# A change to a kernel

A Trainium2 kernel in Tile for eight cores. Each change is traced through the code before it is run; then its result is given, and at the end why.

## The inputs

From the reference program:

~~~python
D_MODEL = 1024
BATCH = 1
SEQ = 2048
DEPTH = 2
N_MIXERS = 3
BLOCK = 128
NORM_EPS = 1e-6
SB_HEADS = 16
SB_HEAD_DIM = 64
SB_WIDTH = SB_HEADS * SB_HEAD_DIM
MLA_HEADS = 8
MLA_NOPE_DIM = 128
MLA_ROPE_DIM = 64
MLA_QK_DIM = MLA_NOPE_DIM + MLA_ROPE_DIM
MLA_V_DIM = 128
MLA_Q_RANK = 256
MLA_KV_RANK = 128
MLA_WIDTH = MLA_HEADS * MLA_V_DIM
ROPE_THETA = 10000.0
SWA_HEADS = 16
SWA_KV_HEADS = 4
SWA_GROUP = SWA_HEADS // SWA_KV_HEADS
SWA_HEAD_DIM = 64
SWA_WINDOW = 128
SWA_WIDTH = SWA_HEADS * SWA_HEAD_DIM
kernel_name = 'hybrid_sb_mla_swa_gated_trunk'
_drawn_inputs = setup_float32
def setup_float32(seed: int = 0) -> dict:
    key = jax.random.key(0)
    ks = jax.random.split(key, 24)
    sb_in = 4 * SB_WIDTH
    mla_in = MLA_Q_RANK + MLA_KV_RANK + MLA_ROPE_DIM + MLA_WIDTH
    swa_in = SWA_WIDTH + 2 * SWA_KV_HEADS * SWA_HEAD_DIM + SWA_WIDTH
    return {
        'x': jax.random.normal(ks[0], (BATCH, SEQ, D_MODEL), jnp.float32),
        'l0_norm': _gain(ks[1], D_MODEL),
        'l0_w_in': _dense(ks[2], D_MODEL, sb_in),
        'l0_w_out': _dense(ks[3], SB_WIDTH, D_MODEL),
        'l1_norm': _gain(ks[4], D_MODEL),
        'l1_w_in': _dense(ks[5], D_MODEL, mla_in),
        'l1_q_a_norm': _gain(ks[6], MLA_Q_RANK),
        'l1_w_uq': _dense(ks[7], MLA_Q_RANK, MLA_HEADS * MLA_QK_DIM),
        'l1_kv_a_norm': _gain(ks[8], MLA_KV_RANK),
        'l1_w_ukv': _dense(ks[9], MLA_KV_RANK, MLA_HEADS * (MLA_NOPE_DIM + MLA_V_DIM)),
        'l1_q_head_norm': _gain(ks[10], MLA_QK_DIM),
        'l1_k_head_norm': _gain(ks[11], MLA_QK_DIM),
        'l1_w_out': _dense(ks[12], MLA_WIDTH, D_MODEL),
        'l2_norm': _gain(ks[13], D_MODEL),
        'l2_w_in': _dense(ks[14], D_MODEL, swa_in),
        'l2_q_head_norm': _gain(ks[15], SWA_HEAD_DIM),
        'l2_k_head_norm': _gain(ks[16], SWA_HEAD_DIM),
        'l2_sinks': 0.5 * jax.random.normal(ks[17], (SWA_HEADS,), jnp.float32),
        'l2_w_out': _dense(ks[18], SWA_WIDTH, D_MODEL),
        'l3_norm': _gain(ks[19], D_MODEL),
        'l3_w_in': _dense(ks[20], D_MODEL, sb_in),
        'l3_w_out': _dense(ks[21], SB_WIDTH, D_MODEL),
    }
def setup_float32(seed=0):
    import zlib
    import numpy as np
    out = dict(_drawn_inputs(seed))
    spreads = {}
    factors = {'l0_norm': 4.636,
     'l1_norm': 8.0,
     'l1_q_a_norm': 8.0,
     'l1_kv_a_norm': 8.0,
     'l1_q_head_norm': 8.0,
     'l1_k_head_norm': 8.0}
    for name, (base, spread) in spreads.items():
        noise = np.random.default_rng([zlib.crc32(name.encode()), seed]).standard_normal(out[name].shape)
        drawn = base * np.exp(spread * noise) if base else spread * noise
        out[name] = __import__('jax').numpy.asarray(drawn.astype(out[name].dtype))
    for name, factor in factors.items():
        out[name] = (out[name] * factor).astype(out[name].dtype)
    return out
def setup_inputs():
    return {k: jnp.asarray(v).astype(jnp.bfloat16) for k, v in setup_float32(0).items()}
~~~

## The kernel

This version passes the check below. Parts that the changes do not touch are left out, as marked.

~~~python
import math
import numpy as np
import ml_dtypes
import concourse.bass as bass
from concourse import mybir
AF = mybir.ActivationFunctionType
OP = mybir.AluOpType
AX = mybir.AxisListType
BF = mybir.dt.bfloat16
F16 = mybir.dt.float16
F32 = mybir.dt.float32
I32 = mybir.dt.int32
GROUPS = [list(range(8))]
S = 2048
D = 1024
# ... lines 16 to 22 left out
class _Off:
    def __init__(self, t, lo):
        self.t, self.lo = t, lo
    def __getitem__(self, idx):
        a, b, c = idx
        return self.t[a, b, c.start - self.lo:c.stop - self.lo]
def _consts():
    ident = np.eye(128, dtype=np.float32)
# ... lines 31 to 33 left out
    ones = np.ones((128, 128), np.float32)
    sel = np.zeros((128, 128), np.float32)
    sel[:64] = 1.0
    fold = np.tile(np.eye(64, dtype=np.float32), (2, 2))
    c = np.concatenate([ident, tri, neg8, ones, sel, fold], axis=1)
    half = 32
    inv = (10000.0 ** (-np.arange(half, dtype=np.float32) / half)).astype(np.float32)
    ang = inv[:, None] * np.arange(S, dtype=np.float32)[None, :]
    cos, sin = np.cos(ang), np.sin(ang)
    cs = np.concatenate([cos, cos, -sin, sin], axis=0).astype(np.float32)
    causal = np.where(i[None, :] <= i[:, None], 0.0, -1.0e9).astype(np.float32)
    dif = np.eye(128, dtype=np.float32) - np.eye(128, k=-1, dtype=np.float32)
# ... lines 46 to 60 stand in the diff
    out = outs[0]
# ... lines 62 to 67 stand in the diff
         tc.sbuf_pool(name="act", bufs=1) as act, \
         tc.sbuf_pool(name="wk", bufs=2) as wk, \
# ... lines 70 to 91 stand in the diff
                in_=ins["l0_w_in"][:, bass.ds(pid * 128 + j * 1024, 128)].rearrange("(k p) f -> p k f", p=128))
        identf = cst.tile([128, 128], F32, name="identf")
        c64 = cst.tile([128, 1], F16, name="c64")
        nc.vector.memset(c64[:], 0.5)
        onesf = cst.tile([128, 128], F32, name="onesf")
        nc.gpsimd.memset(onesf[:], 1.0)
        def rstd(dst, ssq, dim, shape, extra=1.0):
            xs = wk.tile(shape, F32, name=f"nx{len(cnt)}", tag=f"nx{shape[1]}", bufs=1)
            t = wk.tile(shape, F32, name=f"nt{len(cnt)}", tag=f"nt{shape[1]}", bufs=1)
            cnt.append(0)
            nc.vector.tensor_scalar(xs[:], ssq, 1.0 / dim, EPS, OP.mult, OP.add)
            nc.vector.tensor_scalar(dst.bitcast(I32), xs[:].bitcast(I32), -0.5, 1597463007.0, OP.mult, OP.add)
            for it in range(2):
                nc.vector.scalar_tensor_tensor(t[:], dst, -0.5, dst, OP.mult, OP.mult)
# ... lines 106 to 111 stand in the diff
        for a in range(2):
            junk = lp.tile([128, D], BF, name=f"junk{a}", tag="L")
            nc.scalar.activation(junk[:], xn[a][:], AF.Square, accum_out=s0[:, a:a + 1])
# ... lines 115 to 129 stand in the diff
        sg = act.tile([128, S], F16, name="sg")
        v = act.tile([128, 16, 128], F16, name="v")
        dv = act.tile([128, 20, 128], F16, name="dv")
# ... lines 133 to 146 stand in the diff
            for n, (j, dst) in enumerate(((0, qT), (1, kT), (3, sg))):
                pp = pm.tile([128, 512], F32, name=f"pj{c}{j}", tag="mm")
                for k in range(8):
                    nc.tensor.matmul(pp[:], w0[:, k, j * 128:(j + 1) * 128], xT[:, :, k, :], start=(k == 0), stop=(k == 7))
                    if k == 3:
                        yield
                nc.vector.tensor_copy(dst[:, cs], pp[:])
                yield
            pv = pm.tile([128, 4, 128], F32, name=f"pv{c}", tag="mm")
            for t in range(4):
                for k in range(8):
                    for e in range(2):
                        nc.tensor.matmul(pv[e * 64:(e + 1) * 64, t, :], xT[:, t * 2 + e, k, :], w0[:, k, 256:384],
                                         start=(k == 0), stop=(k == 7), skip_group_check=True)
                if t == 1:
                    yield
            nc.vector.tensor_copy(v[:, c * 4:c * 4 + 4, :], pv[:])
            yield
            if c == 0:
                nc.gpsimd.memset(v0n[:], 0.0)
                nc.vector.tensor_scalar(v0n[0:1, :], v[0:1, 0, :], -1.0, None, OP.mult)
                pb = pm.tile([128, 128], F32, name="pb", tag="mm")
                nc.tensor.matmul(pb[:], ones, v0n[:], start=True, stop=True)
                nc.vector.tensor_copy(v0b[:], pb[:])
            lo = 4 * c - 1 if c else 0
            for part in range(2 if c else 1):
                if part:
                    pd = pm.tile([128, 128], F32, name=f"pd{c}1", tag="mm")
                    blocks = [4 * c - 1]
                else:
                    pd = pm.tile([128, 4, 128], F32, name=f"pd{c}0", tag="mm")
                    blocks = range(4 * c, 4 * c + 4)
                for b in blocks:
                    dst = pd[:] if part else pd[:, b - 4 * c, :]
                    end = b == 4 * c + 3
                    nc.tensor.matmul(dst, dif, v[:, b, :], start=True, stop=end)
                    if not end:
                        nc.tensor.matmul(dst, nxt, v[:, b + 1, :], start=False, stop=True)
                if part:
                    nc.vector.tensor_copy(dv[:, c * 5 - 1, :], pd[:])
                else:
                    nc.vector.tensor_copy(dv[:, c * 5:c * 5 + 4, :], pd[:])
# ... lines 189 to 194 stand in the diff
                lt = L[c, j]
                for tb in range(max(0, j - 4 * c), 4):
                    for h in range(2):
                        nc.tensor.matmul(C[:, j, tb, h:h + 1], lt[:, h, tb * 128:(tb + 1) * 128], ones[:, 0:1], start=True, stop=True)
            for j in range(4 * c + 3, -1, -1):
                lo = max(0, j - 4 * c) * 128
                ts = slice(c * 512 + lo, (c + 1) * 512)
                z = pz.tile([128, 2, 512], F32, name=f"za{c}_{j}", tag="z")
                for h in range(2):
# ... lines 204 to 210 stand in the diff
                if j >= 4 * c:
                    blk = lt[:, :, lo:lo + 128]
                    nc.gpsimd.affine_select(out=blk, in_=blk, pattern=[[0, 2], [1, 128]], compare_op=OP.is_gt, fill=0.0,
                                            base=0, channel_multiplier=-1)
                L[c, j] = lt
                if j + 2 <= 4 * c + 3:
                    colsum(j + 2)
# ... lines 218 to 224 stand in the diff
                nc.vector.tensor_tensor(cum[:, j + 1, lo:4, :], cum[:, j + 2, lo:4, :], C[:, j + 1, lo:4, :], OP.add)
# ... lines 226 to 240 stand in the diff
                o = po.tile([128, 4, 2, 64], F32, name=f"o{c}_{j}", tag="o")
                jc, ji = j // 4, j % 4
                slot = jc * 5 + (3 if i == 3 else 4 if ji == 3 else ji)
                for tb in range(lo, 4):
                    for h in range(2):
                        nc.tensor.matmul(o[:, tb, h, :], at[:, h, tb * 128:(tb + 1) * 128], dv[:, slot, h * 64:(h + 1) * 64],
                                         start=True, stop=True)
# ... lines 248 to 255 stand in the diff
                z = pz.tile([128, 2, 512], F32, name=f"zb{c}_{j}", tag="z")
                lt = L.pop((c, j))
                for h in range(2):
                    nc.tensor.matmul(z[:, h, lo:512], tri, lt[:, h, lo:512], start=True, stop=True)
                at = wk.tile([128, 2, 512], F16, name=f"at{c}_{j}", tag="at", bufs=3)
                nc.scalar.activation(at[:, :, lo:512], z[:, :, lo:512], AF.Exp)
                if i >= 0:
                    blk = at[:, :, lo:lo + 128]
                    nc.gpsimd.affine_select(out=blk, in_=blk, pattern=[[0, 2], [1, 128]], compare_op=OP.is_gt, fill=0.0,
                                            base=0, channel_multiplier=-1)
# ... lines 266 to 297 stand in the diff
        gqa = cst.tile([128, 2], BF, name="gqa")
        gkva = cst.tile([128, 1], BF, name="gkva")
        g1 = cst.tile([128, 8], BF, name="g1")
        gn = cst.tile([128, 1], F32, name="gn")
        K = {}
        def hold(dst, srct):
            nc.gpsimd.tensor_copy(dst, srct)
        def load_small():
            uq = ins["l1_w_uq"][:, :].rearrange("(k p) f -> p k f", p=128)
            nc.sync.dma_start(out=wq[:, :, 0:192], in_=uq)
            nc.sync.dma_start(out=wq[:, :, 192:224], in_=uq[:, :, 160:192])
# ... lines 309 to 328 left out
            nc.gpsimd.tensor_tensor(gn[:], K["gqn"][:], K["gkn"][:], OP.mult)
            for c in range(2):
                nc.gpsimd.tensor_scalar(csk[:, c, :], csk[:, c, :], K["gkr"][:, 0:1], None, OP.mult)
        def load_wo(dst, name):
            for q in range(4):
                nc.sync.dma_start(out=dst[:, 2 * q:2 * q + 2, :],
                                  in_=ins[name][256 * q:256 * q + 256, :].rearrange("(k p) f -> p k f", p=128))
        def load_w1():
            wi = ins["l1_w_in"][:, :].rearrange("(k p) f -> p k f", p=128)
            nc.sync.dma_start(out=w1[:, :, 0:448], in_=wi[:, :, 0:448])
            nc.sync.dma_start(out=w1[:, :, 448:480], in_=wi[:, :, 416:448])
# ... lines 340 to 357 stand in the diff
                pp = pm.tile([128, 4, 128], F32, name=f"op{C}{m2}", tag="mm")
                for m in range(4):
                    mm = m2 * 4 + m
                    nc.tensor.matmul(pp[:, m, :], xr[:, C, mm * 128:(mm + 1) * 128], ident, start=True, stop=False)
                    for k in range(8):
# ... lines 363 to 371 stand in the diff
            yield
            r1 = wk.tile([128, 128], F32, name=f"r1{C}", tag="r1", bufs=1)
            rstd(r1[:], ps[:], D, [128, 128])
            pay = wk.tile([128, 5, 128], F16, name=f"pay{C}", tag="pay", bufs=1)
            pl = pm.tile([128, 4, 128], F32, name=f"pl{C}", tag="mm")
            for m in range(4):
                for k in range(8):
# ... lines 379 to 388 stand in the diff
            nc.tensor.matmul(ps2[:, 1, :], ones, sq2[:, 2, :], start=True, stop=False)
            nc.tensor.matmul(ps2[:, 1, :], ones, sq2[:, 2, :], start=False, stop=True)
            nc.tensor.matmul(ps2[:, 2, :], sel, sq2[:, 3, :], start=True, stop=True)
            nc.vector.tensor_scalar(pay[:, 4, :], ps2[:, 2, :], 1.0 / 64, None, OP.mult)
            r2 = wk.tile([128, 256], F32, name=f"r2{C}", tag="r2", bufs=1)
            rstd(r2[:], ps2[:, 0:2, :].rearrange("p a b -> p (a b)"), 256, [128, 256])
            for m in range(2):
                nc.vector.scalar_tensor_tensor(pay[:, m, :], lat[:, m, :], gqa[:, m:m + 1], r2[:, 0:128], OP.mult, OP.mult)
            nc.vector.scalar_tensor_tensor(pay[:, 2, :], lat[:, 2, :], gkva[:, 0:1], r2[:, 128:256], OP.mult, OP.mult)
            kc = wk.tile([128, 128], F16, name=f"kc{C}", tag="kc", bufs=1)
            nc.vector.tensor_tensor(kc[:], lat[:, 3, :], csk[:, C, :], OP.mult)
            pk = pm.tile([128, 128], F32, name=f"pk{C}", tag="mm")
            nc.tensor.matmul(pk[:], fold, kc[:], start=True, stop=True)
# ... lines 402 to 418 stand in the diff
            gt = G[C]
# ... lines 420 to 438 stand in the diff
                s1 = wk.tile([128, 512], BF, name=f"s1{c}", tag="th")
                nc.scalar.activation(s1[:], pn[:], AF.Square)
                nc.vector.tensor_scalar(qn[:, cs], pn[:], gn[:, 0:1], None, OP.mult)
                pr = pm.tile([128, 512], F32, name=f"pr{c}", tag="mm")
                for k in range(2):
                    nc.tensor.matmul(pr[:], wq[:, k, 128:256], lat(k), start=(k == 0), stop=(k == 1))
                s2 = wk.tile([128, 512], BF, name=f"s2{c}", tag="sl")
                nc.scalar.activation(s2[:], pr[:], AF.Square)
                nc.vector.scalar_tensor_tensor(qr[:, cs], pr[:], K["gqr"][:, 0:1], csq[:], OP.mult, OP.mult)
                yield
                ps = pm.tile([128, 4], F32, name=f"psq{c}", tag="mm")
# ... lines 450 to 455 left out
                pk = pm.tile([128, 512], F32, name=f"pkn{c}", tag="mm")
                nc.tensor.matmul(pk[:], wkv[:, 0:128], lat(2), start=True, stop=True)
                s3 = wk.tile([128, 512], BF, name=f"s3{c}", tag="th")
                nc.scalar.activation(s3[:], pk[:], AF.Square)
                kt = wk.tile([128, 512], F32, name=f"kt{c}", tag="tmp", bufs=3)
                nc.vector.tensor_copy(kt[:], pk[:])
                ps2 = pm.tile([128, 4], F32, name=f"psk{c}", tag="mm")
# ... lines 463 to 468 left out
                prk = pm.tile([128, 512], F32, name=f"prk{c}", tag="mm")
                for t in range(4):
                    dgk = wk.tile([128, 128], F32, name=f"dgk{c}{t}", tag="dgk")
                    nc.vector.tensor_scalar(dgk[:], identf[:], rkc[:, t:t + 1], None, OP.mult)
                    nc.tensor.matmul(prk[:, t * 128:(t + 1) * 128], onesf[:], dgk[:], start=True, stop=True)
                nc.vector.tensor_tensor(kn[:, cs], kt[:], prk[:], OP.mult)
                nc.vector.tensor_tensor(kr[:, cs].rearrange("p (a b) -> p a b", a=4), lat(3),
                                        prk[:].rearrange("p (a b) -> p a b", a=4), OP.mult)
                yield
                pv = pm.tile([128, 4, 128], F32, name=f"pvm{c}", tag="mm")
                for t in range(4):
# ... lines 480 to 590 stand in the diff
~~~

## The check

Each version is built for the chip and then run in the instruction-level simulator with its race detector on. The run must end, and the outputs must be finite and agree with the reference within bounds. A version can fail by a data race, a semaphore race, a deadlock, NaN or inf, wrong values, a read of memory that it has not written, or a refusal by the build. The simulator fills memory that was never written with NaN and refuses most reads of bytes that still belong to an earlier tile. Tile gives a tile its slot at its first write; tiles of one tag take their slots in the order in which the code first writes them, while other ready work may be reordered; a deadlock over slots is found when the kernel is built. The race detector takes semaphore waits and drains, with what follows from them, as order. Queue order serves between TensorE's matmuls and transposes, except in the row-tile case below; on another engine it does not order a compute instruction's write after an earlier compute instruction's read, whatever the distance. It also counts as data races, when nothing orders them, two engines on one PSUM bank and 32-partition quadrant, reads included; two matmuls from different row tiles of one tiling mode into one bank and quadrant; and two Pool instructions in which different Q7 cores both read or both write the same 16 partitions, the cores being counted from each operand's start partition. A wait on an engine's compute instruction covers its earlier compute instructions. Most reads of SBUF or PSUM bytes last written under another tensor's name are refused, padding included.

## Change 1, to the kernel above

~~~diff
--- before.py
+++ after.py
@@ -46,15 +46,23 @@
     nxt = np.zeros((128, 128), np.float32)
     nxt[0, 127] = -1.0
     return np.concatenate([c, causal, dif, nxt], axis=1).astype(ml_dtypes.bfloat16), cs
-def _mix(main, filler, n):
-    for _ in main:
-        for _ in range(n):
-            if next(filler, StopIteration) is StopIteration:
-                break
-def _run(*gens):
-    for g in gens:
-        for _ in g:
-            pass
+class _Fill:
+    def __init__(self):
+        self.gens = []
+    def add(self, *gens):
+        self.gens.extend(gens)
+    def step(self, n=1):
+        while n and self.gens:
+            try:
+                next(self.gens[0])
+                n -= 1
+            except StopIteration:
+                self.gens.pop(0)
+    def drain(self):
+        self.step(10 ** 9)
+def _space(n):
+    for _ in range(n):
+        yield
 def kernel(tc, ins, outs):
     nc = tc.nc
     x = ins["x"]
@@ -62,6 +70,7 @@
     c_np, cs_np = _consts()
     c_dram = nc.inline_tensor(c_np)
     cs_dram = nc.inline_tensor(cs_np)
+    csh_dram = nc.inline_tensor(cs_np.astype(np.float16))
     pid = nc.sync.partition_id()
     with tc.sbuf_pool(name="cst", bufs=1) as cst, \
          tc.sbuf_pool(name="wp", bufs=1) as wp, \
@@ -70,22 +79,26 @@
          tc.sbuf_pool(name="lp", bufs=13) as lp, \
          tc.psum_pool(name="pz", bufs=2) as pz, \
          tc.psum_pool(name="pm", bufs=2) as pm, \
-         tc.psum_pool(name="po", bufs=2) as po:
+         tc.psum_pool(name="po", bufs=2) as po, \
+         tc.manual_schedule():
+        warm = cst.tile([128, 2], F32, name="warm")
+        nc.vector.memset(warm[:], 0.0)
+        nc.scalar.activation(warm[:, 0:1], warm[:, 1:2], AF.Softplus)
         xn = []
         for a in range(2):
             t = lp.tile([128, D], BF, name=f"xn{a}", tag="L")
             for b in range(2):
                 nc.sync.dma_start(out=t[b * 64:(b + 1) * 64, :], in_=x[0, bass.ds(pid * 64 + (2 * a + b) * 512, 64), :])
             xn.append(t)
-        gbc = wk.tile([128, D], BF, name="gbc", tag="lat", bufs=1)
-        nc.gpsimd.dma_start(gbc[:], ins["l0_norm"][:].partition_broadcast(128))
+        g0 = cst.tile([128, 8], BF, name="g0")
+        nc.sync.dma_start(g0[:], ins["l0_norm"][:].rearrange("(k p) -> p k", p=128))
         cb = cst.tile([128, 9 * 128], BF, name="cb")
         nc.sync.dma_start(cb[:], c_dram[:, :])
         ident, tri, ones, sel, fold = (cb[:, 0:128], cb[:, 128:256], cb[:, 384:512], cb[:, 512:640], cb[:, 640:768])
         causal = cb[:, 768:896]
         dif = cb[:, 896:1024]
         nxt = cb[:, 1024:1152]
-        w0 = wp.tile([128, 8, 512], BF, name="w0")
+        w0 = wp.tile([128, 8, 512], BF, name="w0", tag="w0")
         for j in (0, 1, 3, 2):
             nc.sync.dma_start(
                 out=w0[:, :, j * 128:(j + 1) * 128],
@@ -106,6 +119,14 @@
                 nc.vector.tensor_tensor(t[:], t[:], xs[:], OP.mult)
                 nc.vector.scalar_tensor_tensor(dst, t[:], 1.5, dst, OP.add, OP.mult)
         cnt = []
+        x01 = wp.tile([128, 2, 8, 8, 64], F16, name="x01", tag="x01")
+        x23 = wp.tile([128, 2, 8, 8, 64], F16, name="x23", tag="x23")
+        xc = [x01[:, 0], x01[:, 1], x23[:, 0], x23[:, 1]]
+        def gather_x(c):
+            with tc.collective(replica_groups=GROUPS, shared_outs=[xc[c]], sems=1) as cc:
+                (r,) = cc.sems
+                inc = cc.remote_dma_broadcast_einops(xc[c], xh[:, :, c * 64:(c + 1) * 64], remote_sem=r, repeat="R p k t -> S p R k t")
+                cc.wait_inc(r, inc, acquire=[xc[c]])
         xh = wk.tile([128, 8, 256], F16, name="xh", tag="sq1", bufs=1)
         s0 = wk.tile([128, 2], F32, name="s0", tag="s0", bufs=1)
         r0 = wk.tile([128, 2], F32, name="r0", tag="r0", bufs=1)
@@ -115,15 +136,16 @@
         for a in range(2):
             rstd(r0[:, a:a + 1], s0[:, a:a + 1], D, [128, 1])
             t = lp.tile([128, D], F16, name=f"xs{a}", tag="L")
-            nc.vector.scalar_tensor_tensor(t[:], xn[a][:], r0[:, a:a + 1], gbc[:], OP.mult, OP.mult)
+            nc.vector.tensor_scalar(t[:], xn[a][:], r0[:, a:a + 1], None, OP.mult)
             for q in range(2):
                 pp = pm.tile([128, 4, 128], F32, name=f"xt{a}{q}", tag="mm")
                 for k in range(4):
                     kk = q * 4 + k
                     nc.tensor.matmul(pp[:, k, :], t[:, kk * 128:(kk + 1) * 128], ident, start=True, stop=True)
-                eng = nc.scalar.copy if q else nc.vector.tensor_copy
-                eng(xh[:, q * 4:q * 4 + 4, a * 128:(a + 1) * 128], pp[:])
-        x1 = act.tile([128, 2, 8, 128], F16, name="x1")
+                qs = slice(q * 4, q * 4 + 4)
+                nc.vector.tensor_tensor(xh[:, qs, a * 128:(a + 1) * 128], pp[:], g0[:, qs].unsqueeze(2).to_broadcast([128, 4, 128]), OP.mult)
+            gather_x(2 * a)
+            gather_x(2 * a + 1)
         x1g = wk.tile([128, 8, 128], F16, name="x1g", bufs=1)
         qT = act.tile([128, S], F16, name="qT")
         kT = act.tile([128, S], F16, name="kT")
@@ -133,14 +155,6 @@
         v0n = act.tile([128, 128], F16, name="v0n")
         v0b = act.tile([128, 128], F32, name="v0b")
         og = act.tile([128, S], F16, name="og")
-        xc = {}
-        def gather_x(c):
-            dst = wp.tile([128, 8, 8, 64], F16, name=f"xc{c}", tag="xc", bufs=2)
-            with tc.collective(replica_groups=GROUPS, shared_outs=[dst[:]], sems=1) as cc:
-                (r,) = cc.sems
-                inc = cc.remote_dma_broadcast_einops(dst[:], xh[:, :, c * 64:(c + 1) * 64], remote_sem=r, repeat="R p k t -> S p R k t")
-                cc.wait_inc(r, inc, acquire=[dst[:]])
-            xc[c] = dst
         def proj0(c):
             cs = slice(c * 512, (c + 1) * 512)
             xT = xc[c]
@@ -189,6 +203,9 @@
             yield
         L = {}
         W = {}
+        A = {}
+        TH = {}
+        OA = {}
         def phase_a(c):
             C = po.tile([128, 16, 4, 2], F32, name=f"C{c}", tag="o")
             def colsum(j):
@@ -204,7 +221,7 @@
                     hp = slice(h * 64, h * 64 + 64)
                     nc.tensor.matmul(z[:, h, lo:512], kT[hp, j * 128:(j + 1) * 128], qT[hp, ts], start=True, stop=True)
                 if lo:
-                    lt = _Off(lp.tile([128, 2, 512 - lo], F16, name=f"L{c}_{j}", tag=f"L{lo}", bufs=1), lo)
+                    lt = _Off(lp.tile([128, 2, 512 - lo], F16, name=f"L{c}_{j}", tag=f"L{lo}", bufs=2), lo)
                 else:
                     lt = lp.tile([128, 2, 512], F16, name=f"L{c}_{j}", tag="L")
                 nc.scalar.activation(lt[:, :, lo:512], z[:, :, lo:512], AF.Softplus, scale=0.125)
@@ -218,7 +235,7 @@
                 yield
             colsum(1)
             colsum(0)
-            cum = wk.tile([128, 17, 4, 2], F32, name=f"cum{c}", tag="cum", bufs=1)
+            cum = wk.tile([128, 17, 4, 2], F32, name=f"cum{c}", tag="cum", bufs=2)
             nc.gpsimd.memset(cum[:, 0:4 * c + 5], 0.0)
             for j in range(4 * c + 2, -2, -1):
                 lo = max(0, j + 1 - 4 * c)
@@ -226,15 +243,16 @@
             W[c] = cum
             yield
         def phase_b(c):
-            cs = slice(c * 512, (c + 1) * 512)
-            w = wk.tile([128, 17, 4, 2], F32, name=f"w{c}", tag="w", bufs=1)
-            acc = wk.tile([128, 4, 2, 64], F32, name=f"acc{c}", tag="acc", bufs=1)
+            w = wk.tile([128, 17, 4, 2], F32, name=f"w{c}", tag="w", bufs=2)
+            acc = [wk.tile([128, 4, 2, 64], F32, name=f"acc{c}{e}", tag=f"acc{e}", bufs=1) for e in range(2)]
+            A[c] = acc
             pend = []
             def setup():
+                nc.gpsimd.memset(acc[1][:], 0.0)
                 nc.scalar.activation(w[:, 0:4 * c + 5], W[c][:, 0:4 * c + 5], AF.Exp, scale=-1.0)
-                nc.vector.tensor_tensor(acc[:], v0b[:].rearrange("p (h d) -> p h d", h=2).unsqueeze(1).to_broadcast([128, 4, 2, 64]),
+                nc.vector.tensor_tensor(acc[0][:], v0b[:].rearrange("p (h d) -> p h d", h=2).unsqueeze(1).to_broadcast([128, 4, 2, 64]),
                                         w[:, 0].unsqueeze(3).to_broadcast([128, 4, 2, 64]), OP.mult)
-                nc.vector.tensor_tensor(acc[:], acc[:], v[:, 4 * c:4 * c + 4, :].rearrange("p t (h d) -> p t h d", h=2), OP.add)
+                nc.vector.tensor_tensor(acc[0][:], acc[0][:], v[:, 4 * c:4 * c + 4, :].rearrange("p t (h d) -> p t h d", h=2), OP.add)
             def av(j, at):
                 i = j - 4 * c
                 lo = max(0, i)
@@ -248,8 +266,8 @@
                 tmp = wk.tile([128, 4, 2, 64], F32, name=f"tm{c}_{j}", tag="tmp", bufs=3)
                 nc.vector.tensor_tensor(tmp[:, lo:4], o[:, lo:4], w[:, j + 1, lo:4, :].unsqueeze(3).to_broadcast([128, 4 - lo, 2, 64]),
                                         OP.mult)
-                eng = nc.vector if j % 3 == 2 else nc.gpsimd
-                eng.tensor_tensor(acc[:, lo:4], acc[:, lo:4], tmp[:, lo:4], OP.add)
+                e = 0 if j % 3 == 2 or j == 0 else 1
+                (nc.vector, nc.gpsimd)[e].tensor_tensor(acc[e][:, lo:4], acc[e][:, lo:4], tmp[:, lo:4], OP.add)
             for j in range(4 * c + 3, -1, -1):
                 i = j - 4 * c
                 lo = max(0, i) * 128
@@ -266,32 +284,44 @@
                 if j == 4 * c + 3:
                     setup()
                 pend.append((j, at))
-                if len(pend) > 1:
+                if len(pend) > 2:
                     av(*pend.pop(0))
                 yield
             av(*pend.pop(0))
             th = wk.tile([128, 512], F16, name=f"th{c}", tag="th")
-            nc.scalar.activation(th[:], sg[:, cs], AF.Tanh, scale=0.5)
+            nc.scalar.activation(th[:], sg[:, c * 512:(c + 1) * 512], AF.Tanh, scale=0.5)
+            TH[c] = th
+            yield
+            av(*pend.pop(0))
+        def finish_b(c):
+            cs = slice(c * 512, (c + 1) * 512)
+            acc = A[c]
             sl = wk.tile([128, 512], F16, name=f"sl{c}", tag="sl")
-            nc.vector.scalar_tensor_tensor(sl[:], th[:], 1.0, sg[:, cs], OP.add, OP.mult)
-            ah = wk.tile([128, 4, 128], F16, name=f"ah{c}", tag="ah", bufs=1)
-            nc.vector.tensor_copy(ah[:], acc[:].rearrange("p t h d -> p t (h d)"))
-            ot = po.tile([128, 4, 128], F32, name=f"ot{c}", tag="o")
+            nc.vector.scalar_tensor_tensor(sl[:], TH[c][:], 1.0, sg[:, cs], OP.add, OP.mult)
+            yield
+            ah = wk.tile([128, 4, 128], F16, name=f"ah{c}", tag="ah", bufs=2)
+            nc.vector.tensor_tensor(ah[:], acc[0][:].rearrange("p t h d -> p t (h d)"), acc[1][:].rearrange("p t h d -> p t (h d)"), OP.add)
+            yield
+            ot = pm.tile([128, 4, 128], F32, name=f"ot{c}", tag="mm")
             for t in range(4):
                 nc.tensor.matmul(ot[:, t, :], ah[:, t, :], ident, start=True, stop=True)
             nc.vector.scalar_tensor_tensor(og[:, cs], ot[:].rearrange("p t f -> p (t f)"), 0.5, sl[:], OP.mult, OP.mult)
-            yield
-        def exchange(name, src, dt=F16, rearrange=None, repeat=None, shape=None, bufs=1):
-            dst = wp.tile(shape, dt, name=name, tag="xc", bufs=2) if name[:2] in ("ya", "la") else \
-                act.tile(shape, dt, name=name, tag="x" + {"ob": "oa"}.get(name[:2], name[:2]), bufs=bufs)
-            with tc.collective(replica_groups=GROUPS, shared_outs=[dst[:]], sems=1) as cc:
+            if c % 2:
+                C = c // 2
+                OA[C] = exchange(f"oa{C}", og[:, C * 1024:(C + 1) * 1024].rearrange("p (s f) -> p s f", s=8),
+                                 rearrange="R p S f -> S p R f", shape=[128, 8, 128])
+            yield
+        def exchange(name, src, dt=F16, rearrange=None, repeat=None, shape=None, dst=None, tag=None, bufs=1):
+            if dst is None:
+                dst = wp.tile(shape, dt, name=name, tag=tag or "x" + name[:2], bufs=bufs)[:]
+            with tc.collective(replica_groups=GROUPS, shared_outs=[dst], sems=1) as cc:
                 (r,) = cc.sems
-                inc = cc.remote_dma_broadcast_einops(dst[:], src, remote_sem=r, rearrange=rearrange, repeat=repeat)
-                cc.wait_inc(r, inc, acquire=[dst[:]])
+                inc = cc.remote_dma_broadcast_einops(dst, src, remote_sem=r, rearrange=rearrange, repeat=repeat)
+                cc.wait_inc(r, inc, acquire=[dst])
             return dst
         wq = wp.tile([128, 2, 256], BF, name="wq")
         wkv = wp.tile([128, 256], BF, name="wkv")
-        w1 = wp.tile([128, 8, 1536], BF, name="w1")
+        w1 = wp.tile([128, 8, 1536], BF, name="w1", tag="w1")
         xr = act.tile([128, 2, D], BF, name="xr")
         wo0 = wp.tile([128, 8, D], BF, name="wo0", tag="wo")
         csk = cst.tile([128, 2, 128], F32, name="csk")
@@ -340,18 +370,19 @@
             nc.sync.dma_start(out=w1[:, :, 480:512], in_=wi[:, :, 384:416])
             for q in range(4):
                 nc.sync.dma_start(out=w1[:, :, 512 + 256 * q:768 + 256 * q], in_=wi[:, :, 448 + 256 * q:704 + 256 * q])
-        qn = act.tile([128, S], F16, name="qn")
-        qr = act.tile([128, S], F16, name="qr")
-        kn = act.tile([128, S], F16, name="kn")
-        kr = act.tile([128, S], F16, name="kr")
-        vm = act.tile([128, 16, 128], F16, name="vm")
         gm = og
         X = {}
         G = {}
+        def late_tiles():
+            nonlocal x1, vm, qn, qr, kn, kr
+            t = wp.tile([128, 4096], F16, name="late", tag="w0")
+            x1 = t[:, 0:2048].rearrange("p (c m t) -> p c m t", c=2, m=8)
+            vm = t[:, 2048:4096].rearrange("p (b f) -> p b f", b=16)
+            t = wp.tile([128, 4, 2048], F16, name="qk", tag="x23")
+            qn, qr, kn, kr = (t[:, i] for i in range(4))
+        x1 = vm = qn = qr = kn = kr = None
         def mla_in(C):
-            oa = exchange(f"oa{C}", og[:, C * 1024:(C + 1) * 1024].rearrange("p (s f) -> p s f", s=8),
-                          rearrange="R p S f -> S p R f", shape=[128, 8, 128])
-            yield
+            oa = OA[C]
             sq = wk.tile([128, 8, 128], BF, name=f"sq1{C}", tag="sq1", bufs=1)
             for m2 in range(2):
                 ms = slice(m2 * 4, m2 * 4 + 4)
@@ -363,9 +394,12 @@
                         nc.tensor.matmul(pp[:, m, :], wo0[:, k, mm * 128:(mm + 1) * 128], oa[:, k, :], start=False, stop=(k == 7))
                     if m % 2:
                         yield
-                nc.vector.tensor_copy(x1[:, C, ms, :], pp[:])
-                nc.gpsimd.tensor_tensor(x1g[:, ms], x1[:, C, ms], g1[:, ms].unsqueeze(2).to_broadcast([128, 4, 128]), OP.mult)
-                nc.vector.tensor_tensor(sq[:, ms], x1[:, C, ms], x1[:, C, ms], OP.mult)
+                (nc.scalar.copy if C else nc.vector.tensor_copy)(x1[:, C, ms, :], pp[:])
+                nc.vector.tensor_tensor(x1g[:, ms], pp[:], g1[:, ms].unsqueeze(2).to_broadcast([128, 4, 128]), OP.mult)
+                if C:
+                    nc.scalar.activation(sq[:, ms], pp[:], AF.Square)
+                else:
+                    nc.gpsimd.tensor_tensor(sq[:, ms], x1[:, C, ms], x1[:, C, ms], OP.mult)
             ps = pm.tile([128, 128], F32, name=f"ssq1{C}", tag="mm")
             for k in range(8):
                 nc.tensor.matmul(ps[:], ones, sq[:, k, :], start=(k == 0), stop=(k == 7))
@@ -379,10 +413,22 @@
                     nc.tensor.matmul(pl[:, m, :], w1[:, k, m * 128:(m + 1) * 128], x1g[:, k, :], start=(k == 0), stop=(k == 7))
                 if m % 2:
                     yield
+            gt = wk.tile([128, 8, 128], F16, name=f"gt{C}", tag="sq1", bufs=1)
+            def gates(m2):
+                pg = pm.tile([128, 4, 128], F32, name=f"pg{C}{m2}", tag="mm")
+                for m in range(4):
+                    mm = m2 * 4 + m
+                    for k in range(8):
+                        nc.tensor.matmul(pg[:, m, :], w1[:, k, 512 + mm * 128:512 + (mm + 1) * 128], x1g[:, k, :],
+                                         start=(k == 0), stop=(k == 7))
+                    if m % 2:
+                        yield
+                nc.vector.tensor_tensor(gt[:, m2 * 4:m2 * 4 + 4, :], pg[:], r1[:].unsqueeze(1).to_broadcast([128, 4, 128]), OP.mult)
             lat = wk.tile([128, 4, 128], F32, name=f"lat{C}", tag="lat", bufs=1)
             nc.vector.tensor_tensor(lat[:], pl[:], r1[:].unsqueeze(1).to_broadcast([128, 4, 128]), OP.mult)
             sq2 = wk.tile([128, 4, 128], BF, name=f"sq2{C}", tag="sq2", bufs=1)
             nc.vector.tensor_tensor(sq2[:], lat[:], lat[:], OP.mult)
+            yield from gates(0)
             ps2 = pm.tile([128, 3, 128], F32, name=f"ssq2{C}", tag="mm")
             nc.tensor.matmul(ps2[:, 0, :], ones, sq2[:, 0, :], start=True, stop=False)
             nc.tensor.matmul(ps2[:, 0, :], ones, sq2[:, 1, :], start=False, stop=True)
@@ -402,17 +448,7 @@
             nc.vector.tensor_copy(pay[:, 3, :], pk[:])
             X[C] = exchange(f"la{C}", pay[:], repeat="R p f t -> S p R f t", shape=[128, 8, 5, 128])
             yield
-            gt = wk.tile([128, 8, 128], F16, name=f"gt{C}", tag="sq1", bufs=1)
-            for m2 in range(2):
-                pg = pm.tile([128, 4, 128], F32, name=f"pg{C}{m2}", tag="mm")
-                for m in range(4):
-                    mm = m2 * 4 + m
-                    for k in range(8):
-                        nc.tensor.matmul(pg[:, m, :], w1[:, k, 512 + mm * 128:512 + (mm + 1) * 128], x1g[:, k, :],
-                                         start=(k == 0), stop=(k == 7))
-                    if m % 2:
-                        yield
-                nc.vector.tensor_tensor(gt[:, m2 * 4:m2 * 4 + 4, :], pg[:], r1[:].unsqueeze(1).to_broadcast([128, 4, 128]), OP.mult)
+            yield from gates(1)
             G[C] = gt
             yield
         def mla_gate(C):
@@ -420,19 +456,23 @@
             tt = wk.tile([128, 8, 128], F16, name=f"tt{C}", tag="lat", bufs=1)
             nc.scalar.activation(tt[:], gt[:], AF.Tanh, scale=0.5)
             nc.vector.scalar_tensor_tensor(gt[:], tt[:], 1.0, gt[:], OP.add, OP.mult)
-            G[C] = exchange(f"ga{C}", gt[:], rearrange="R p S f -> S p R f", shape=[128, 8, 128])
+            G[C] = exchange(f"ga{C}", gt[:], rearrange="R p S f -> S p R f", shape=[128, 8, 128], bufs=2)
         sc = 1.0 / math.sqrt(192.0)
         rqc = act.tile([128, 16], F32, name="rqc")
         def mla_up(C):
             la = X[C]
+            cq = []
+            for n in range(2):
+                t = wk.tile([128, 512], F16, name=f"csq{C}{n}", tag="csq", bufs=2)
+                nc.sync.dma_start(t[:], csh_dram[:, (2 * C + n) * 512:(2 * C + n + 1) * 512])
+                cq.append(t)
             for n in range(2):
                 rs = slice(n * 4, n * 4 + 4)
                 c = C * 2 + n
                 cs = slice(c * 512, (c + 1) * 512)
                 def lat(f):
                     return la[:, rs, f, :]
-                csq = wk.tile([128, 512], F32, name=f"csq{c}", tag="csq", bufs=1)
-                nc.sync.dma_start(csq[:], cs_dram[:, cs])
+                csq = cq[n]
                 pn = pm.tile([128, 512], F32, name=f"pn{c}", tag="mm")
                 for k in range(2):
                     nc.tensor.matmul(pn[:], wq[:, k, 0:128], lat(k), start=(k == 0), stop=(k == 1))
@@ -480,111 +520,159 @@
                     nc.tensor.matmul(pv[:, t, :], la[:, n * 4 + t, 2, :], wkv[:, 128:256], start=True, stop=True)
                 nc.vector.tensor_copy(vm[:, c * 4:c * 4 + 4, :], pv[:])
                 yield
-        def mla_attn(tb):
-            ga = G[tb // 8]
+        P = {}
+        def attn_s(tb, u):
             n = (tb + 1) * 128
             ts = slice(tb * 128, (tb + 1) * 128)
-            nt = (n + 1023) // 1024
-            zs = []
-            mx = wk.tile([128, 2], F32, name=f"mx{tb}", tag="mx")
-            for u in range(nt):
-                w = min(1024, n - u * 1024)
+            w = min(1024, n - u * 1024)
+            if u == 0:
+                P[tb] = (wk.tile([128, 2], F32, name=f"nm{tb}", tag="nm", bufs=3), wk.tile([128, 2], F32, name=f"sm{tb}", tag="sm", bufs=3), [])
+            nm, sm, p = P[tb]
+            if n <= 512:
+                z = pm.tile([128, 512], F32, name=f"s{tb}_{u}", tag="mm")
+            else:
                 z = pz.tile([128, 1024], F32, name=f"s{tb}_{u}", tag="z")
-                for b in range(0, w, 512):
-                    e = min(512, w - b)
-                    ks = slice(u * 1024 + b, u * 1024 + b + e)
-                    last = u * 1024 + b + e == n
-                    nc.tensor.matmul(z[:, b:b + e], qn[:, ts], kn[:, ks], start=True, stop=False)
-                    nc.tensor.matmul(z[:, b:b + e], qr[:, ts], kr[:, ks], start=False, stop=not last)
-                    if last:
-                        nc.tensor.matmul(z[:, b + e - 128:b + e], ident, causal, start=False, stop=True)
-                nc.vector.reduce_max(mx[:, u:u + 1], z[:, 0:w], axis=AX.X)
-                zs.append((z, w))
-            nm = wk.tile([128, 1], F32, name=f"nm{tb}", tag="nm")
+            for b in range(0, w, 512):
+                e = min(512, w - b)
+                ks = slice(u * 1024 + b, u * 1024 + b + e)
+                last = u * 1024 + b + e == n
+                nc.tensor.matmul(z[:, b:b + e], qn[:, ts], kn[:, ks], start=True, stop=False)
+                nc.tensor.matmul(z[:, b:b + e], qr[:, ts], kr[:, ks], start=False, stop=not last)
+                if last:
+                    nc.tensor.matmul(z[:, b + e - 128:b + e], ident, causal, start=False, stop=True)
+            mx = wk.tile([128, 1], F32, name=f"mx{tb}{u}", tag="mx")
+            nc.vector.reduce_max(mx[:], z[:, 0:w], axis=AX.X)
+            nc.vector.tensor_scalar(nm[:, u:u + 1], mx[:], rqc[:, tb:tb + 1], -1.0, OP.mult, OP.mult)
+            pu = lp.tile([128, 1024], F16, name=f"p{tb}_{u}", tag="L")
+            p.append(pu)
+            nc.scalar.activation(pu[:, 0:w], z[:, 0:w], AF.Exp, bias=nm[:, u:u + 1], scale=rqc[:, tb:tb + 1],
+                                 accum_out=sm[:, u:u + 1])
+        def attn_n(tb):
+            nm, sm, p = P[tb]
+            nt = len(p)
+            rs = wk.tile([128, 2], F32, name=f"rs{tb}", tag="rs")
+            dg = [wk.tile([128, 128], F16, name=f"dg{tb}{u}", tag="dg", bufs=4) for u in range(nt)]
             if nt == 2:
-                nc.vector.tensor_tensor(mx[:, 0:1], mx[:, 0:1], mx[:, 1:2], OP.max)
-            nc.vector.tensor_scalar(nm[:], mx[:, 0:1], rqc[:, tb:tb + 1], -1.0, OP.mult, OP.mult)
-            p = [lp.tile([128, 1024], F16, name=f"p{tb}_{u}", tag="L") for u in range(nt)]
-            sm = wk.tile([128, 2], F32, name=f"sm{tb}", tag="sm")
-            for u, (z, w) in enumerate(zs):
-                nc.scalar.activation(p[u][:, 0:w], z[:, 0:w], AF.Exp, bias=nm[:, 0:1], scale=rqc[:, tb:tb + 1],
-                                     accum_out=sm[:, u:u + 1])
-            rs = wk.tile([128, 1], F32, name=f"rs{tb}", tag="rs")
-            if nt == 2:
-                nc.vector.tensor_tensor(rs[:], sm[:, 0:1], sm[:, 1:2], OP.add)
-                nc.vector.reciprocal(rs[:], rs[:])
+                nt_ = wk.tile([128, 1], F32, name=f"nn{tb}", tag="nn")
+                f = wk.tile([128, 2], F32, name=f"f{tb}", tag="f")
+                nc.vector.tensor_tensor(nt_[:], nm[:, 0:1], nm[:, 1:2], OP.min)
+                nc.scalar.activation(f[:], nm[:], AF.Exp, bias=nt_[:, 0:1], scale=-1.0)
+                nc.vector.tensor_tensor(sm[:], sm[:], f[:], OP.mult)
+                nc.vector.tensor_tensor(rs[:, 0:1], sm[:, 0:1], sm[:, 1:2], OP.add)
+                nc.vector.reciprocal(rs[:, 0:1], rs[:, 0:1])
+                for u in range(2):
+                    nc.vector.tensor_scalar(dg[u][:], ident, f[:, u:u + 1], rs[:, 0:1], OP.mult, OP.mult)
             else:
-                nc.vector.reciprocal(rs[:], sm[:, 0:1])
-            dg = wk.tile([128, 128], F16, name=f"dg{tb}", tag="dg")
-            nc.vector.tensor_scalar(dg[:], ident, rs[:, 0:1], None, OP.mult)
+                nc.vector.reciprocal(rs[:, 0:1], sm[:, 0:1])
+                nc.vector.tensor_scalar(dg[0][:], ident, rs[:, 0:1], None, OP.mult)
+            P[tb] = (p, dg)
+        def attn_av(tb):
+            p, dg = P.pop(tb)
+            nt = len(p)
+            ga = G[tb // 8]
+            ts = slice(tb * 128, (tb + 1) * 128)
             pt = [lp.tile([128, 8, 128], F16, name=f"pt{tb}_{u}", tag="L") for u in range(nt)]
             nb = tb + 1
+            o = po.tile([128, 128], F32, name=f"om{tb}", tag="o")
+            def av(b0):
+                for b in range(b0, min(nb, b0 + 4)):
+                    nc.tensor.matmul(o[:], vm[:, b, :], pt[b // 8][:, b % 8, :], start=(b == 0), stop=(b == nb - 1))
             for b0 in range(0, nb, 4):
                 b1 = min(nb, b0 + 4)
                 pp = pm.tile([128, 4, 128], F32, name=f"tp{tb}_{b0}", tag="mm")
                 for b in range(b0, b1):
-                    nc.tensor.matmul(pp[:, b - b0, :], p[b // 8][:, (b % 8) * 128:(b % 8 + 1) * 128], dg[:], start=True, stop=True)
-                eng = nc.scalar.copy if (b0 // 4) % 2 else nc.vector.tensor_copy
+                    nc.tensor.matmul(pp[:, b - b0, :], p[b // 8][:, (b % 8) * 128:(b % 8 + 1) * 128], dg[b // 8][:], start=True, stop=True)
+                eng = nc.vector.tensor_copy if (b0 // 4) % 3 == 0 else nc.scalar.copy
                 eng(pt[b0 // 8][:, b0 % 8:b0 % 8 + b1 - b0, :], pp[:, 0:b1 - b0, :])
-            o = po.tile([128, 128], F32, name=f"om{tb}", tag="o")
-            for b in range(nb):
-                nc.tensor.matmul(o[:], vm[:, b, :], pt[b // 8][:, b % 8, :], start=(b == 0), stop=(b == nb - 1))
+                if b0:
+                    av(b0 - 4)
+                if b0 % 8 == 4:
+                    yield
+            av((nb - 1) // 4 * 4)
             nc.vector.scalar_tensor_tensor(gm[:, ts], o[:], 0.5, ga[:, tb % 8, :], OP.mult, OP.mult)
+            yield
+        def attn(tbs):
+            prev = None
+            for tb in tbs:
+                for u in range(tb // 8 + 1):
+                    attn_s(tb, u)
+                    yield
+                if prev is not None:
+                    yield from attn_av(prev)
+                attn_n(tb)
+                prev = tb
+            yield from attn_av(prev)
         def mla_out(C):
             oa = exchange(f"ob{C}", gm[:, C * 1024:(C + 1) * 1024].rearrange("p (s f) -> p s f", s=8),
-                          rearrange="R p S f -> S p R f", shape=[128, 8, 128])
+                          rearrange="R p S f -> S p R f", shape=[128, 8, 128], tag="xoa")
+            yield
+            yb = wp.tile([128, 2, 8, 512], BF, name=f"yb{C}", tag=("wo", "w1")[C])
             for n in range(2):
                 pp = pm.tile([128, 512], F32, name=f"fo{C}{n}", tag="mm")
+                for m in range(4):
+                    nc.tensor.matmul(pp[:, m * 128:(m + 1) * 128], x1[:, C, n * 4 + m, :], ident, start=(m == 0), stop=False)
                 for k in range(8):
-                    nc.tensor.matmul(pp[:], oa[:, k, :], wo1[:, k, n * 512:(n + 1) * 512], start=(k == 0), stop=False)
-                for m in range(4):
-                    nc.tensor.matmul(pp[:, m * 128:(m + 1) * 128], x1[:, C, n * 4 + m, :], ident, start=False, stop=(m == 3))
-                y = wk.tile([128, 512], BF, name=f"y{C}{n}", tag="y", bufs=1)
+                    nc.tensor.matmul(pp[:], oa[:, k, :], wo1[:, k, n * 512:(n + 1) * 512], start=False, stop=(k == 7))
+                    if k == 3:
+                        yield
+                y = wk.tile([128, 512], BF, name=f"y{C}{n}", tag="ah", bufs=2)
                 nc.vector.tensor_copy(y[:], pp[:])
-                ya = exchange(f"ya{C}{n}", y[:], dt=BF, repeat="R p f -> S p R f", shape=[128, 8, 512], bufs=2)
+                ya = exchange(f"ya{C}{n}", y[:], dt=BF, repeat="R p f -> S p R f", dst=yb[:, n])
                 nc.sync.dma_start(out=out[0, C * 1024:(C + 1) * 1024, n * 512:(n + 1) * 512].rearrange("(r p) f -> p r f", p=128),
-                                  in_=ya[:])
+                                  in_=ya)
+                yield
         id_dram = nc.inline_tensor(np.eye(128, dtype=np.float32))
-        gather_x(0)
-        gather_x(1)
-        _run(proj0(0))
-        gather_x(2)
-        f = proj0(1)
-        _mix(phase_a(0), f, 2)
-        _run(f)
-        hold(wq[0:1, 0, 0:1], qT[0:1, 512:513])
-        hold(xr[0:1, :, 0:1], qT[0:1, 512:514].unsqueeze(2))
+        F = _Fill()
+        def main(gen, n):
+            for _ in gen:
+                F.step(n)
+        F.add(proj0(0))
+        F.drain()
+        hold(wq[0:1, 0, 0:1], x23[0:1, 1, 0, 0, 0:1])
+        hold(xr[0:1, :, 0:1], x23[0:1, 1, 0, 0, 0:2].unsqueeze(2))
         load_small()
-        gather_x(3)
-        _run(phase_b(0))
-        hold(wo0[0:1, :, 0:1], kT[0:1, 512:520].unsqueeze(2))
+        hold(wo0[0:1, :, 0:1], x23[0:1, 1, 0, 0, 0:8].unsqueeze(2))
         load_wo(wo0, "l0_w_out")
-        f = proj0(2)
-        _mix(phase_a(1), f, 2)
-        _run(f)
-        hold(w1[0:1, 0, 0:1536:256], kT[0:1, 512:518])
+        hold(w1[0:1, 0, 0:1536:256], x23[0:1, 1, 0, 0, 0:6])
         load_w1()
-        _run(phase_b(1))
-        f = proj0(3)
-        m0 = mla_in(0)
-        next(m0)
-        _mix(phase_a(2), f, 1)
-        _run(f)
-        _run(phase_b(2))
-        _mix(phase_a(3), m0, 1)
-        _run(m0)
+        F.add(proj0(1))
+        main(phase_a(0), 2)
+        F.drain()
+        wo1 = wp.tile([128, 8, D], BF, name="wo1", tag="x01")
+        load_wo(wo1, "l1_w_out")
+        F.add(proj0(2))
+        main(phase_a(1), 1)
+        F.drain()
+        main(phase_b(0), 0)
+        F.add(finish_b(0), proj0(3))
+        F.step(2)
+        main(phase_b(1), 1)
+        F.drain()
+        late_tiles()
+        F.add(finish_b(1), _space(5))
+        main(phase_a(2), 1)
+        F.drain()
+        F.add(mla_in(0))
+        main(phase_b(2), 1)
+        F.drain()
         mla_gate(0)
-        f = mla_up(0)
-        _mix(phase_b(3), f, 1)
-        _run(f)
-        _run(mla_in(1))
+        F.add(finish_b(2), _space(3), mla_up(0))
+        main(phase_a(3), 1)
+        F.drain()
+        F.add(attn(range(4)))
+        main(phase_b(3), 1)
+        F.drain()
+        F.add(finish_b(3))
+        F.drain()
+        F.add(attn(range(4, 8)))
+        F.step(6)
+        m1 = mla_in(1)
+        main(m1, 0)
         mla_gate(1)
-        wo1 = wp.tile([128, 8, D], BF, name="wo1", tag="wo")
-        load_wo(wo1, "l1_w_out")
-        for tb in range(8):
-            mla_attn(tb)
-        _run(mla_up(1))
-        mla_out(0)
-        for tb in range(8, 16):
-            mla_attn(tb)
-        mla_out(1)
+        F.drain()
+        F.add(mla_out(0))
+        main(mla_up(1), 1)
+        F.add(attn(range(8, 16)))
+        F.drain()
+        F.add(mla_out(1))
+        F.drain()
~~~

### Trace

1. Hunks in order.
 - `_mix`/`_run` become `_Fill` (a queue of generators, head first) and `_space`.
 - `csh_dram` (F16) is added; `tc.manual_schedule()` is entered with the pools; `warm` is added.
 - `gbc` becomes `g0`, with the gain applied after the transposes.
 - Gathers land in `x01`/`x23` (wp, one slot each); all four are issued early.
 - `L128`..`L384` and `cum` go to 2 slots. `w` goes to 2. `acc` splits into `acc0` (vector) and `acc1` (Pool). av lags by 2. `finish_b` is split off, `ot` moves to `pm`, and the `oa` exchange moves into it.
 - `exchange` takes `dst`/`tag`. `late_tiles` reuses tags `w0` and `x23`; `wo1` takes `x01`; `yb` takes `wo`/`w1`.
 - `mla_in` splits its gates; `csq` becomes F16 with 2 slots; `xga` gets 2.
 - Attention becomes `attn_s`/`attn_n`/`attn_av` with a maximum per 1024 columns. The driver is rewritten.

2. Front. `g0` is loaded before use. The product reads one PSUM input (`pp`) and one SBUF broadcast, which is legal on VectorE. `xc[c]` is `[128,8,8,64]`, so `xT[:, :, k, :]` keeps its shape. `hold(wo0[0:1, :, 0:1], x23[0:1, 1, 0, 0, 0:8].unsqueeze(2))` gives [1,8,1] on both sides. `x23[:,1]` is written by `gather_x(3)` first. Closed.

3. Reused slots. `wo1` on `x01`: `proj0(0)` and `proj0(1)` are drained first. `late_tiles()` comes after `proj0(3)` is drained, so `w0` and `x23` have no later reader. `late` is 8192 bytes, equal to `w0`; `qk` is 16384, equal to `x23`. `x1`, `vm` and the rest are bound in `kernel`, so `nonlocal` is legal, and their users run later. `yb0` on `wo` follows `mla_in(1)`, the last reader of `wo0`; `yb1` on `w1` likewise. `oa0`, `oa1`, `ob0`, `ob1` share `xoa` in turn, each read before the next. Closed.

4. Does `acc` at one slot block? `phase_b(1)` writes `acc[0]` in its first trip. `F.step(2)` before it runs `finish_b(0)` through the `ah` add, the last read of the old pair. `finish_b(1)` and `finish_b(2)` are drained before `phase_b(2)` and `phase_b(3)`. The explicit `F.step(2)` is needed exactly if instructions keep the written order. Closed.

5. Two accumulators: Pool adds only to `acc[1]`, VectorE only to `acc[0]`; j = 0 goes to VectorE. `acc[1]` is zeroed in `setup`. `pend` keeps two, and the two final `av` calls flush them. The values add in `ah`. Closed.

6. Softmax over two chunks: `nm[u] = -m_u*r`. `f = exp(-nm[u] + min(nm))` is `exp(m_u - max)`. `sm*f` summed gives the denominator, and `dg[u]` carries `f[u]*rs`. Both columns of `sm` and `nm` are written when nt = 2; only column 0 is read otherwise. Values close.

7. PSUM: `pz` 2×2 banks, `pm` 2, `po` 2, eight in all. `mla_in` for C = 1 has ACT and VectorE both read `pp`; Tile orders same-bank pairs of engines. During phases a and b, `pm` is used only by the filler, which runs one generator at a time. Closed.

8. Space, in bytes.
 - wp: 8192+16384+16384+24576+16384+1024+512+2048+10240+4096 = 99840.
 - act: 30528.
 - lp: 13×2048 + 2×3072 = 32768.
 - wk: about 44736.
 - cst: about 4704.
 - The sum is about 212576. The Trainium skill's SBUF page gives about 208 KiB usable, 212992, so about 416 bytes remain for the small tiles of the lines left out. It is very tight and not decided by the printed lines.

9. Tag `L` has 13 slots. `phase_a(3)` makes full tiles for j = 0..12 (lo = 0), which is 13; j = 13, 14, 15 go to `L128`..`L384`. Each `L[3,j]` is last read in `phase_b(3)` at its own j by `nc.tensor.matmul(z[:, h, lo:512], tri, lt[:, h, lo:512], ...)`. Entering `phase_b(3)`, all 13 slots are live. Before this change the filler there was `mla_up(0)`, which takes no `L`. Now it is `F.add(attn(range(4)))`. Does that need a fourteenth slot?
 - Trip j = 15: pops the `L384` tile and yields. `F.step(1)` runs `attn_s(0,0)`, whose `pu = lp.tile([128, 1024], F16, name=f"p{tb}_{u}", tag="L")` is first written by the Exp on ACT. No slot is free; the first to be released is `L[3,12]`, at j = 12.
 - Trip j = 14: pops `L256`; its `at` Exp stands behind p0's Exp on ACT. The filler then emits `attn_n(0)` and `attn_s(1,0)`, which wants another slot.
 - Trip j = 13: pops `L128`. The filler emits `attn_av(0)`, whose transpose matmul reads p0 on TensorE.
 - Trip j = 12: only now comes the `tri` matmul that reads `L[3,12]`, behind the p0 transpose on TensorE.

10. Is there a cycle? In written order p0's Exp waits for the release of `L[3,12]`. That release waits for `zb3_12`'s matmul. That matmul stands on TensorE after the transpose of p0, which waits for the Exp. `zb3_12` also needs the z slot of `zb3_14`, whose Exp is behind p0's on ACT. Both queues close the cycle. The Trainium skill's PSUM page calls ScalarE's queue strict FIFO and says matmuls start in program order, so the chip cannot get round it.

11. Could a reordering scheduler escape? If ready work could be lifted, `zb3_14`, `zb3_13` and `zb3_12` could go ahead of p0's Exp and free slots. `o3_14`, held behind `om0` on tag `o`, would then also go, since `zb3_11` and `zb3_10` need only z slots whose Exps have `at` slots (`at15` freed by av(15)). There would be no cycle then. But the change enters `tc.manual_schedule()` around everything, its name saying that the code's order is the schedule, and step 4 fits that. How that call treats a full tag is not printed, so this stays a strong likelihood rather than a certainty.

12. Elsewhere: `phase_a(1)` before `phase_b(0)` holds 1 + 5 tiles in `L` and two in each small tag, which fit. `F.step(6)` leaves pt5, p6 and the open `om5` while `mla_in(1)` uses only `pm`; fine.

13. Weighing: the fillers' order is right for `acc`, `xoa`, `sq1` and the reused weight slots, but `attn(range(4))` asks for tag `L` three trips before a slot can be freed, with the order fixed by hand. The forecast is a slot deadlock, found at the build. The second risk is the SBUF total of step 8. A pass requires that the builder still lifts ready work.

Verdict before the run: it deadlocks (chance of passing: 27 in 100).

### Result

The version deadlocked.

~~~text
concourse.bass_interp.DeadlockException: Deadlock detected!
Tile p0_0_2154 (needed by I-2155, InstActivation from kernel.py::548) is waiting for a slot of tag 'L' of pool 'lp' (bufs=13); all of that tag's slots are held by L3_0_2088, L3_10_1796, L3_11_1785, L3_12_1775, L3_1_2075, L3_2_2056, L3_3_2028, L3_4_1969, L3_5_1944, L3_6_1925, L3_7_1897, L3_8_1838, L3_9_1809.
If the tiles on a line above must be live at the same time, raise bufs= for their tag or give some of them another tag.
Core 0, ins I-2160, InstActivation from kernel.py::279 deadlocked waiting for instruction I-2155, InstActivation from kernel.py::548 to start in instruction I-2160
Core 0, ins I-2161, InstTensorScalarAffineSelect from kernel.py::282 deadlocked waiting for instruction I-2160, InstActivation from kernel.py::279 to complete in instruction I-2161
Core 0, ins I-2164, InstReciprocal from kernel.py::566 deadlocked waiting for instruction I-2155, InstActivation from kernel.py::548 to complete in instruction I-2164
Core 0, ins I-2165, InstTensorScalarPtr from kernel.py::567 deadlocked waiting for instruction I-2164, InstReciprocal from kernel.py::566 to complete in instruction I-2165
Core 0, ins I-2173, InstTensorReduce from kernel.py::544 deadlocked waiting for instruction I-2165, InstTensorScalarPtr from kernel.py::567 to start in instruction I-2173
Core 0, ins I-2174, InstTensorScalarPtr from kernel.py::545 deadlocked waiting for instruction I-2173, InstTensorReduce from kernel.py::544 to complete in instruction I-2174
Core 0, ins I-2176, InstActivation from kernel.py::548 deadlocked waiting for instruction I-2173, InstTensorReduce from kernel.py::544 to complete in instruction I-2176
Core 0, ins I-2176, InstActivation from kernel.py::548 deadlocked waiting for instruction I-2174, InstTensorScalarPtr from kernel.py::545 to complete in instruction I-2176
[cut]
~~~

## Trying a fix

Step 9 found this. p0_0_2154, the first `pu` of attn_s(0,0), wants a fourteenth slot of tag `L`; the message's 13 holders are L3_0 to L3_12. The filler must start after trip j = 12, whose `tri` matmul ends the first holder.

~~~diff
--- before.py
+++ after.py
@@ -660,5 +660,5 @@
         main(phase_a(3), 1)
         F.drain()
-        F.add(attn(range(4)))
+        F.add(_space(3), attn(range(4)))
         main(phase_b(3), 1)
         F.drain()
~~~

`_space(3)` spends the steps after j = 15, 14 and 13. p0, p1, pt0 and p2 then come after the last reads of L[3,12], L[3,11], L[3,10] and L[3,9], so each finds a slot. The nine attention steps fit in the 17 of `phase_b(3)`. No tile is added. The tight SBUF total and a later fault in the rewritten exchanges remain the risks; a pass is somewhat likelier than not. Chance of passing: 68 in 100.

The patched version passed the check.

The run confirms that p0's Exp now finds a slot and that no second fault was hidden; the patched version was not run on a chip. It cures the fault, giving up attention filler in three trips. The try's "nine attention steps" is wrong: `attn(range(4))` yields eight times. Its "must" is too strong: more slots or another tag would also free the write, but one more `L` slot takes 2048 bytes, against about 416 in step 8.

## Why change 1 failed

The deciding rule is the check's: a tile takes its slot at its first write, and under the order fixed here that write does not step aside for the later instructions that would free a slot. In the old kernel the filler beside `phase_b(3)` was `mla_up(0)`, which takes no `L` tile, so thirteen slots were enough. The repair changes the order itself, so it is a cure.

On a chip. The build stops while the instructions are being ordered, so no program exists and nothing reaches a chip.

The trace in hindsight. The forecast was right. Steps 9 and 10 decided it and hold: the count of tag `L`, and the ring through ACT and the z slots.

Step 11 rested on a guess about `tc.manual_schedule()`; the result settles that later ready work did not get p0's Exp its slot. Step 8 left the space sum undecided because of left-out lines; the patched version adds no tile and passes, so the tiles fit. Step 12's slots around `F.step(6)` also stand unchanged in the patched version. Step 6 drops a factor: by its own `nm[u] = -m_u*r`, `f` is `exp(r*(m_u - max))`; its conclusion on the values stands.

To carry over. When filler work that takes tiles of a tag is interleaved, in a hand-fixed order, with the loop that releases that tag, count the slots live at the first write of each tile that the filler takes, and find the trip that frees the next one; with no slot to spare, put the write after that trip, or give the tag another slot or the tile another tag if the space allows.
